# A change to a kernel

A Trainium2 kernel in raw Bass. Each change is traced through the code before it is run; then its result is given, and at the end why.

## The inputs

From the reference program:

~~~python
D_MODEL = 2048
BATCH = 1
SEQ = 512
DEPTH = 1
DEC_BATCH = 8
DEC_SEQ = 8
PAST_LEN = 4096
PAGE_SIZE = 128
H_RET = 4
DK_RET = 128
DV_RET = 256
H_GLA = 4
DK_GLA = 128
DV_GLA = 256
GLA_RANK = 16
GLA_TEMP = 16.0
D_MIX = H_RET * DV_RET + H_GLA * DV_GLA
CHUNK = 64
ROPE_BASE = 10000.0
PEER_HEADS = 8
PEER_NKEYS = 128
PEER_DQ = 256
PEER_TOPK = 16
PEER_BLOCK = 128
N_EXPERTS = PEER_NKEYS * PEER_NKEYS
EPS = 1e-6
IN_SPLITS = (H_RET * DK_RET, H_RET * DK_RET, H_RET * DV_RET, H_RET * DV_RET,
             H_GLA * DK_GLA, H_GLA * DK_GLA, H_GLA * DV_GLA, H_GLA * DV_GLA, GLA_RANK)
D_IN = sum(IN_SPLITS)
IN_CUTS = tuple(int(c) for c in np.cumsum(IN_SPLITS)[:-1])
kernel_name = "hymba_retnet_gla_peer_step"
_drawn_inputs = setup_inputs
def setup_inputs(seed: int = 0) -> dict:
    key = jax.random.key(seed)
    ks = jax.random.split(key, 20)
    n = jax.random.normal
    f32 = jnp.float32
    return {
        "x_prompt": n(ks[0], (BATCH, SEQ, D_MODEL), f32),
        "x_sample": n(ks[1], (DEC_BATCH, DEC_SEQ, D_MODEL), f32),
        "state_ret": 0.5 * n(ks[2], (DEPTH, DEC_BATCH, H_RET, DK_RET, DV_RET), f32),
        "state_gla": 0.5 * n(ks[3], (DEPTH, DEC_BATCH, H_GLA, DK_GLA, DV_GLA), f32),
        "w_norm_mix": 1.0 + 0.01 * n(ks[4], (DEPTH, D_MODEL), f32),
        "w_in": n(ks[5], (DEPTH, D_MODEL, D_IN), f32) * D_MODEL ** -0.5,
        "w_gla_a2": n(ks[6], (DEPTH, GLA_RANK, H_GLA * DK_GLA), f32) * GLA_RANK ** -0.5,
        "b_gla_a": 0.1 * n(ks[7], (DEPTH, H_GLA * DK_GLA), f32),
        "gn_ret_w": 1.0 + 0.01 * n(ks[8], (DEPTH, H_RET, DV_RET), f32),
        "gn_ret_b": 0.01 * n(ks[9], (DEPTH, H_RET, DV_RET), f32),
        "gn_gla_w": 1.0 + 0.01 * n(ks[10], (DEPTH, H_GLA, DV_GLA), f32),
        "w_out": n(ks[11], (DEPTH, D_MIX, D_MODEL), f32) * D_MIX ** -0.5,
        "w_norm_ffn": 1.0 + 0.01 * n(ks[12], (DEPTH, D_MODEL), f32),
        "w_pq": n(ks[13], (DEPTH, D_MODEL, PEER_HEADS * PEER_DQ), f32) * D_MODEL ** -0.5,
        "sub_keys1": n(ks[14], (DEPTH, PEER_HEADS, PEER_NKEYS, PEER_DQ // 2), f32) * (PEER_DQ // 2) ** -0.5,
        "sub_keys2": n(ks[15], (DEPTH, PEER_HEADS, PEER_NKEYS, PEER_DQ // 2), f32) * (PEER_DQ // 2) ** -0.5,
        "u_tab": n(ks[16], (DEPTH, N_EXPERTS, D_MODEL), f32) * D_MODEL ** -0.5,
        "v_tab": 0.5 * n(ks[17], (DEPTH, N_EXPERTS, D_MODEL), f32),
        "w_norm_final": 1.0 + 0.01 * n(ks[18], (D_MODEL,), f32),
    }
def setup_inputs(seed=0):
    import zlib
    import numpy as np
    out = dict(_drawn_inputs(seed))
    spreads = {}
    factors = {'gn_ret_w': 131.441,
     'gn_ret_b': 123.162,
     'gn_gla_w': 130.406,
     'w_norm_final': 182.834,
     'w_norm_ffn': 34.981}
    for name, (base, spread) in spreads.items():
        noise = np.random.default_rng([zlib.crc32(name.encode()), seed]).standard_normal(out[name].shape)
        drawn = base * np.exp(spread * noise) if base else spread * noise
        out[name] = __import__('jax').numpy.asarray(drawn.astype(out[name].dtype))
    for name, factor in factors.items():
        out[name] = (out[name] * factor).astype(out[name].dtype)
    return out
~~~

## The kernel

This version passes the check below. Parts that the changes do not touch are left out, as marked.

~~~python
import math
from contextlib import ExitStack
import numpy as np
import concourse.bass as bass
from concourse import mybir
F32 = mybir.dt.float32
F32R = mybir.dt.float32r
U32 = mybir.dt.uint32
ALU = mybir.AluOpType
ACT = mybir.ActivationFunctionType
AX = mybir.AxisListType
P = 128
D = 2048
KT = D // P
SEQ, NSEQ, LSEQ = 512, 8, 8
NSMP = NSEQ * LSEQ
TILES = SEQ // P + 1
PTILES = TILES - 1
TP = TILES * P
PAST = 4096
EPS = 1e-6
H, DK, DV = 4, 128, 256
RANK, TEMP = 16, 16.0
PROJ = 2 * (2 * H * DK + 2 * H * DV)
NB = 512
KQ = 4
# ... lines 27 to 41 left out
PLAIN = 3
# ... lines 43 to 52 left out
class Steps:
    def __init__(self, eng, sem):
        self.eng, self.sem, self.base, self.n, self.offset = eng, sem, 0, 0, 0
# ... lines 56 to 64 left out
def bcast(ap, axis, count):
    shape = list(ap.shape)
    shape.insert(axis, count)
    return ap.unsqueeze(axis).broadcast_to(shape)
class Alloc:
    def __init__(self, nc, ctx, name):
        self.nc, self.ctx, self.name, self.sems = nc, ctx, name, []
        ctx.callback(self.clear)
    def clear(self):
        for sem in self.sems:
            self.nc.gpsimd.sem_clear(sem)
        self.nc.all_engine_barrier()
    def sb(self, name, shape, dt=F32):
        return self.ctx.enter_context(self.nc.sbuf_tensor(f"{self.name}_{name}", shape, dt))
    def ps(self, name, shape):
        return self.ctx.enter_context(self.nc.psum_tensor(f"{self.name}_{name}", shape, F32))
    def sem(self, name):
        self.sems.append(self.ctx.enter_context(self.nc.semaphore(f"{self.name}_{name}")))
        return self.sems[-1]
    def gpsimd_dma_sem(self, name):
        return self.nc.alloc_semaphore(f"{self.name}_{name}")
def newton_rsqrt(nc, dve, out, mean, root, tmp):
    dve(nc.vector.reciprocal(out, root))
    dve.wait()
    dve(nc.vector.tensor_tensor(tmp, out, out, ALU.mult))
    dve.wait()
    dve(nc.vector.tensor_tensor(tmp, tmp, mean, ALU.mult))
    dve.wait()
    dve(nc.vector.tensor_scalar(tmp, tmp, -0.5, 1.5, ALU.mult, ALU.add))
    dve.wait()
    dve(nc.vector.tensor_tensor(out, out, tmp, ALU.mult))
    dve.wait()
def project(nc, name, ident, ident_dram, src, w_dram, dst, w_col_dram=None, late=False, squares=None, row=None, small=None,
            residual=None, dense=None, first=False, own=None, held=None, then=None, rstd_all=None, un=None, u_units=None):
    blocks, ks = w_dram.shape[0] if own is None else PLAIN, KT // KQ
    scaled = squares is not None and residual is None
    with ExitStack() as ctx:
        a = Alloc(nc, ctx, name)
        if own is not None:
            hi, lo = own.hi, own.lo
        elif dense is None:
            hi, lo = (a.sb(f"rows_{p}", [P, KT, cols], F32R) for p, cols in (("hi", TP), ("lo", SEQ)))
# ... lines 107 to 114 stand in the diff
        acc = [a.ps(f"acc{t}", [P, NB]) for t in range(TILES)]
        turn = [a.ps(f"turn{b}", [P, 4, P]) for b in range(3)]
        begun = held if first else own
# ... lines 118 to 133 stand in the diff
            row_stored = a.gpsimd_dma_sem("row_stored")
        if small is not None:
            sraw = X[1][:]
            shi, slo = (w[0][:].rearrange("p k n -> p (k n)") for w in (whi, wlo))
# ... lines 138 to 142 left out
            small_in, small_hi, small_lo, small_done, small_copied, small_summed, small_scaled, small_stored, diag_set = (
                a.sem(f"small_{s}") for s in ("in", "hi", "lo", "done", "copied", "summed", "scaled", "stored", "diag"))
        if residual is not None:
            rstep, squared, meaned, rooted, dstep = (a.sem(s) for s in ("rstep", "squared", "meaned", "rooted", "dstep"))
            ss, mean, root, tmp = (a.sb(s, [P, 16])[:, 0:TILES] for s in ("ss", "mean", "root", "tmp"))
# ... lines 148 to 170 left out
        def _(sp):
# ... lines 172 to 209 left out
            if un is not None:
                for n in range(2):
                    sp.wait_ge(lo_done, KQ * (blocks - 1) + n + 1)
                    un.load(sp, n, n, u_units, n)
        if row is not None:
            @block.gpsimd
            def _(pool):
                pool.wait_ge(normed, 1)
                pool.dma_start(row[0], X[0][:]).then_inc(row_stored, 16)
                pool.wait_ge(normed, TILES)
                for x in range(2):
                    pool.dma_start(row[1, x * NSMP:(x + 1) * NSMP, :], X[PTILES % 2][0:NSMP, :]).then_inc(row_stored, 16)
                pool.wait_ge(row_stored, 48)
        @block.scalar
        def _(act):
            def root_of_mean(t):
                R, at = tile_rows(t), slice(t, t + 1)
# ... lines 227 to 232 stand in the diff
                k4 = slice(4 * b, 4 * b + 4)
                if w_col_dram is None:
                    nc.scalar.copy(hi_at(t, k4, R), turn[g % 3][:, :, 0:R]).then_inc(rows_hi, 1)
                    return
                if g == 0:
                    act.wait_ge(w_col_in, 16)
                for k in range(4):
                    ins = nc.scalar.activation(hi_at(t, 4 * b + k, R), turn[g % 3][:, k, 0:R], ACT.Copy,
                                               scale=w_col[:, 4 * b + k:4 * b + k + 1])
                ins.then_inc(rows_hi, 1)
            def split_hi(blk, q):
                act.wait_ge(raw_in[q], 16 * (blk + 1))
                if q < KQ - 1:
                    wait(act, unit_done, (KQ - 1) * (blk - 1) + q + 1)
                else:
                    wait(act, bank_done, TILES * blk)
                nc.scalar.copy(whi[q][:], raw[q][:]).then_inc(hi_done, 1)
# ... lines 250 to 252 left out
            def evacuate(blk, t):
                if t == PTILES:
                    act.wait_ge(bank_done, TILES * blk + t + 1)
                    wait(act, staged, TILES * blk)
                    nc.scalar.copy(low_half[:], acc[t][NSMP:P, :]).then_inc(low_copied, 1)
                elif residual is None:
                    act.wait_ge(bank_done, TILES * blk + t + 1)
                    wait(act, stored[t], 16 * blk)
                    if late:
                        if isinstance(blk, int) and blk == 0:
                            act.wait_ge(normed, t + 1)
                        nc.scalar.activation(stage[t][:], acc[t][:], ACT.Copy, scale=rstd[:, t:t + 1]).then_inc(staged, 1)
                    else:
                        nc.scalar.copy(stage[t][:], acc[t][:]).then_inc(staged, 1)
                act.wait_ge(staged, TILES * blk + t + 1)
                act.dma_start(dst[t * P:(t + 1) * P, bass.ds(blk * NB, NB)], stage[t][:]).then_inc(stored[t], 16)
                if residual is not None:
                    nc.scalar.activation(resid[t][:], stage[t][:], ACT.Square,
                                         accum_out=squares[:, blk, t:t + 1]).then_inc(squared, 1)
                    act.wait_ge(squared, TILES * blk + t + 1)
                    if blk < blocks - 1:
                        load_residual(blk + 1, t)
            if ident_dram is not None:
                act.dma_start(ident[:], ident_dram).then_inc(ident_in, 16)
# ... lines 277 to 289 stand in the diff
            for t in range(1, TILES):
                for b in range(4):
                    split_rows_hi(t, b)
                if late:
                    act.wait_ge(x_in[t % 2], 16 * (t // 2 + 1))
                    root_of_mean(t)
                evacuate(0, t - 1)
            split_hi(1, 0)
            evacuate(0, PTILES)
            def block(blk):
                for q in range(1, KQ):
                    split_hi(blk, q)
                split_hi(blk + 1, 0)
                evacuate_all(blk, evacuate)
            middle(act, block)
            for q in range(1, KQ):
                split_hi(blocks - 1, q)
            if small is not None:
                act.wait_ge(small_in, 16)
                act.wait_ge(unit_done, (KQ - 1) * (blocks - 1) + 1)
                nc.scalar.copy(shi, sraw).then_inc(small_hi, 1)
                for n in range(2):
                    act.wait_ge(raw_in[n], 16 * (blocks + 1))
                    act.wait_ge(unit_done, (KQ - 1) * (blocks - 1) + n + 2)
                    nc.scalar.copy(own.whi[n][:], raw[n][:]).then_inc(own.hi_done, 1)
                act.wait_ge(small_done, 1)
                nc.scalar.copy(sstage[:, 0:SEQ], half[0][0:RANK, :]).then_inc(small_copied, 1)
                nc.scalar.copy(slow, half[1][0:RANK, NSMP:P]).then_inc(small_copied, 1)
# ... lines 318 to 327 stand in the diff
                act.wait_ge(small_stored, 16)
        @block.vector
        def _(vec):
            dve = Steps(vec, dstep) if w_col_dram is not None or residual is not None else None
            def norm_late(t):
                R, at = tile_rows(t), slice(t, t + 1)
                vec.wait_ge(squared, t + 1)
                nc.vector.tensor_scalar(mean[0:R, at], ss[0:R, at], 1.0 / D, EPS, ALU.mult, ALU.add).then_inc(meaned, 1)
                vec.wait_ge(meaned, t + 1)
# ... lines 337 to 350 stand in the diff
                nc.vector.tensor_scalar(X[t % 2][0:R, :], X[t % 2][0:R, :], rstd[0:R, at], None, ALU.mult).then_inc(normed, 1)
            def split_rows_lo(t, b):
                g, R = 4 * t + b, tile_rows(t)
                vec.wait_ge(rows_hi, g + 1)
                k4 = slice(4 * b, 4 * b + 4)
                if w_col_dram is None:
                    nc.vector.tensor_tensor(lo_at(t, k4), turn[g % 3][:, :, 0:R], hi_at(t, k4, R).bitcast(F32),
                                            ALU.subtract).then_inc(rows_lo, 1)
                    return
                for k in range(4):
                    kk = 4 * b + k
                    ins = nc.vector.scalar_tensor_tensor(lo_at(t, kk), turn[g % 3][:, k, 0:R], w_col[:, kk:kk + 1],
                                                         hi_at(t, kk, R).bitcast(F32), ALU.mult, ALU.subtract)
                ins.then_inc(rows_lo, 1)
            def split_lo(blk, q):
                vec.wait_ge(hi_done, KQ * blk + q + 1)
                nc.vector.tensor_tensor(wlo[q][:], raw[q][:], whi[q][:].bitcast(F32), ALU.subtract).then_inc(lo_done, 1)
            def add_halves(blk, t):
# ... lines 369 to 378 left out
                nc.vector.tensor_scalar(stage[t][0:NSMP, :], stage[t][0:NSMP, :], rstd[0:NSMP, t:t + 1], None,
                                        ALU.mult).then_inc(staged, 1)
            def add_residual(blk, t):
                R = tile_rows(t)
                vec.wait_ge(bank_done, TILES * blk + t + 1)
                vec.wait_ge(resid_in[t], 16 * (blk + 1))
                wait(vec, stored[t], 16 * blk)
                if t < PTILES:
                    nc.vector.tensor_tensor(stage[t][:], acc[t][:], resid[t][:], ALU.add).then_inc(staged, 1)
                    return
                vec.wait_ge(low_copied, blk + 1)
                nc.vector.tensor_tensor(low_half[:], low_half[:], resid[t][0:R, :], ALU.add).then_inc(rstep, 1)
                vec.wait_ge(rstep, blk + 1)
# ... lines 392 to 407 stand in the diff
            for t in range(1, TILES):
                for b in range(4):
                    split_rows_lo(t, b)
                if scaled and t + 1 < TILES:
                    scale(t + 1)
                if late:
                    norm_late(t)
                finish_tile(0, t - 1)
            split_lo(1, 0)
            finish_tile(0, PTILES)
            def block(blk):
                for q in range(1, KQ):
# ... lines 420 to 425 left out
            if small is not None:
# ... lines 427 to 432 left out
                nc.vector.tensor_tensor(slo, sraw, shi.bitcast(F32), ALU.subtract).then_inc(small_lo, 1)
                for n in range(2):
                    vec.wait_ge(own.hi_done, n + 1)
                    nc.vector.tensor_tensor(own.wlo[n][:], raw[n][:], own.whi[n][:].bitcast(F32),
                                            ALU.subtract).then_inc(own.lo_done, 1)
                vec.wait_ge(small_copied, 2)
                nc.vector.tensor_tensor(sstage[:, SEQ:SEQ + NSMP], half[1][0:RANK, 0:NSMP], slow, ALU.add).then_inc(small_summed, 1)
                nc.vector.tensor_tensor(sstage[:, 0:SEQ], sstage[:, 0:SEQ], turn[2][0:RANK].rearrange("p a b -> p (a b)"),
                                        ALU.mult).then_inc(small_scaled, 1)
# ... lines 442 to 450 stand in the diff
                g, R = 4 * t + b, tile_rows(t)
                if b == 0:
                    if scaled:
                        pe.wait_ge(normed, t + 1)
                    else:
                        pe.wait_ge(x_in[t % 2], 16 * (t // 2 + 1))
                wait(pe, rows_lo, g - 2)
                for k in range(4):
                    ins = nc.tensor.transpose(turn[g % 3][:, k, 0:R], X[t % 2][0:R, (4 * b + k) * P:(4 * b + k + 1) * P],
                                              ident[0:R, 0:R])
                ins.then_inc(turned, 1)
            def products(blk, q, t):
                if q == 0:
                    wait(pe, staged, TILES * (blk - 1) + t + 1)
                for k in range(ks):
                    kk = q * ks + k
                    first, end = kk == 0, kk == KT - 1
# ... lines 468 to 502 left out
            for t in range(TILES):
                for q in range(KQ):
                    pe.wait_ge(lo_done, q + 1)
# ... lines 506 to 508 left out
                        turn_rows(t + 1, q)
            middle(pe, steady)
            steady(blocks - 1)
def evacuate_all(blk, tile):
# ... lines 513 to 528 stand in the diff
    ks = KT // KQ
    blocks = w_dram.shape[0] - PLAIN
    gated0 = blocks - 4
# ... lines 532 to 538 stand in the diff
        a = Alloc(nc, ctx, name)
        hi, lo, rstd = own.hi, own.lo, own.rstd
        raw, raw_in = held.raw, own.raw_in
        whi, wlo = own.whi, own.wlo
        stage = [a.sb(f"stage{s}", [P, NB]) for s in range(3)]
        on = [a.sb(f"on{s}", [P, NB]) for s in range(2)]
        low_half = a.sb("low_half", [NSMP, NB])
# ... lines 546 to 551 left out
        at, at_s = a.sb("at", [P, 2, P]), a.sb("at_s", [NSMP, 2, NSMP])
        S = a.sb("S", [P, 2, DV])
# ... lines 554 to 564 left out
        sq, var, root, inv, tmp, sdec = (a.sb(n, [P, 2]) for n in ("sq", "var", "root", "inv", "tmp", "sdec"))
# ... lines 566 to 583 left out
        X = a.ps("X", [P, 4 * P])
        sc, zo = X[:, 0:2 * P], X[0:NSMP, 2 * P:4 * P]
        O = a.ps("O", [P, 2, DV])
        hi_done, lo_done = own.hi_done, own.lo_done
        unit_done, bank_done, low_copied, halved, silued, staged = (
            a.sem(s) for s in ("unit_done", "bank_done", "low_copied", "halved", "silued", "staged"))
# ... lines 590 to 596 left out
        q_masked, k_masked, squared, var_made, root_made, mixed, s_mixed, half_turned = (
            a.sem(s) for s in ("q_masked", "k_masked", "squared", "var_made", "root_made", "mixed",
                               "s_mixed", "half_turned"))
        dstep, astep = a.sem("dstep"), a.sem("astep")
# ... lines 601 to 603 left out
        s8_out = [a.gpsimd_dma_sem(f"s8_out{s}") for s in range(2)]
# ... lines 605 to 662 left out
        def wait_unit(eng, n):
            if n % KQ == KQ - 1:
                wait(eng, bank_done, TILES * (n // KQ + 1))
            elif n >= 0:
                wait(eng, unit_done, (KQ - 1) * (n // KQ) + n % KQ + 1)
# ... lines 668 to 670 left out
        def store_landed(eng, e):
            eng.wait_ge(stored[e % 3], 16 * (e // 3 + 1))
        @block.sync
        def _(sp):
# ... lines 675 to 724 left out
            def store(blk, t):
                e, R = TILES * blk + t, rows(t)
                sp.wait_ge(staged, e + 1)
                at_ = slice(t * P, t * P + R)
# ... lines 729 to 734 stand in the diff
                if e - 2 >= TILES * gated0:
                    sp.wait_ge(staged, e - 1)
                if t == SMP:
                    sp.wait_ge(s_stored, 16 * (g + 1))
                else:
                    sp.wait_ge(out_stored[t % 2], 16 * (2 * g + t // 2 + 1))
                sp.dma_start(on[e % 2][0:R, :], normed[t * P:t * P + R, g * NB:(g + 1) * NB]).then_inc(on_in[e % 2], 16)
# ... lines 742 to 777 left out
            for slot in range(SLOTS + 6):
                n, t = divmod(slot, TILES)
                if t == 0 and 0 < n < units:
                    load(n + 2)
                for back in (2, 5):
# ... lines 783 to 797 stand in the diff
        @block.gpsimd
        def _(pool):
            def move_in(k):
                s, group, h = k % 2, k // H, k % H
                wait(pool, s8_out[s], 16 * (k // 2))
                pool.dma_start(S8[s], states[group][:, h].rearrange("b d v -> d b v")).then_inc(s8_in[s], 16)
            def move_out(k):
                s, group, h = k % 2, k // H, k % H
                pool.wait_ge(t_used, t_at["head", k, 3] + 1)
                pool.dma_start(new_states[1][group][:, h].rearrange("b d v -> d b v"), S8[s]).then_inc(s8_out[s], 16)
# ... lines 808 to 834 left out
        def _(act):
            step = Steps(act, astep)
            def split_hi(n):
                act.wait_ge(raw_in[n % 2], 16 * (PLAIN + n // 2 + 1))
                wait_unit(act, n - 2)
                nc.scalar.copy(whi[n % 2][:], raw[n % 2][:]).then_inc(hi_done, 1)
# ... lines 841 to 892 left out
            def squares(m):
# ... lines 894 to 913 left out
            def mixer(slot):
# ... lines 915 to 946 left out
                if s == 7:
                    if i > 0:
                        squares(m)
                    if m + 1 < INST:
                        log_of_z(m + 1)
            for slot in range(SLOTS + 5):
                n, t = divmod(slot, TILES)
                mixer(slot)
                blk, te = evicted_at(slot - 1)
                if blk is not None:
                    evict(blk, te)
                blk, te = evicted_at(slot - 4)
                if blk is not None and blk >= gated0 and te == SMP:
# ... lines 960 to 965 stand in the diff
            tt, mult, sub = nc.vector.tensor_tensor, ALU.mult, ALU.subtract
            stt, ts = nc.vector.scalar_tensor_tensor, nc.vector.tensor_scalar
            def split_lo(n):
                vec.wait_ge(hi_done, n + 1)
                tt(wlo[n % 2][:], raw[n % 2][:], whi[n % 2][:].bitcast(F32), sub).then_inc(lo_done, 1)
            def add_halves(blk):
                e = TILES * blk + SMP
                x = stage[e % 3][0:NSMP, :]
                vec.wait_ge(low_copied, blk + 1)
                wait(vec, stored[e % 3], 16 * (e // 3))
                tt(x, acc[SMP][0:NSMP, :], low_half[:], ALU.add).then_inc(halved, 1)
                if blk < gated0:
                    vec.wait_ge(halved, blk + 1)
                    ts(x, x, rstd[0:NSMP, SMP:SMP + 1], None, mult).then_inc(staged, 1)
# ... lines 980 to 1060 left out
            def decay_args(m):
# ... lines 1062 to 1072 left out
                D = seg(t, "D").rearrange("p (b s j) -> p b s j", s=4, j=BLK)
# ... lines 1074 to 1092 left out
            def weigh(m):
# ... lines 1094 to 1098 left out
                D = seg(t, "D").rearrange("p (b s j) -> p b s j", s=4, j=BLK)
                qs, ks_ = qkT[:, 0:2, cols], qkT[:, 2:4, cols]
                scale = DK ** -0.5
# ... lines 1102 to 1137 left out
            def mask_head(k):
                group, h = k // H, k % 2
                first = TILES * (k // 2)
# ... lines 1141 to 1283 left out
            for slot in range(SLOTS + 6):
# ... lines 1285 to 1288 left out
                blk, te = evicted_at(slot - 1)
                if blk is not None:
                    if te == SMP:
                        add_halves(blk)
                    elif blk >= gated0:
                        gate(blk, te)
                blk, te = evicted_at(slot - 5)
                if blk is not None and blk >= gated0 and te == SMP:
# ... lines 1297 to 1302 stand in the diff
            def products(n, t):
                q, blk, s = n % KQ, n // KQ, n % 2
                if q == 0:
                    if t == SMP:
                        wait(pe, halved, blk)
                    else:
                        wait(pe, staged, TILES * (blk - 1) + t + 1)
                at_ = slice(t * P, (t + 1) * P)
                for k in range(ks):
                    kk = q * ks + k
                    begin, end = kk == 0, kk == KT - 1
                    mm(acc[t][:], hi[:, kk, at_], whi[s][:, k, :], start=begin, stop=False)
# ... lines 1315 to 1351 left out
            def scores_g(m):
# ... lines 1353 to 1356 left out
                D = seg(t, "D").rearrange("p (h g s j) -> p h g s j", h=2, s=4, j=BLK)
# ... lines 1358 to 1395 left out
            def out_head(k):
                first, h = TILES * (k // 2), k % 2
# ... lines 1398 to 1457 left out
def constants():
# ... lines 1459 to 1465 left out
    scale = DK ** -0.5
    def masks(L, n):
# ... lines 1468 to 1472 left out
        k = np.exp((L - 1 - i % L)[None, :] * lg[:, None]) * scale
# ... lines 1474 to 1481 left out
    out = dict(ident=np.eye(P), rope=rope, mask_r=mask_r, mask_rs=mask_rs, qdec=qdec, qdec_s=qdec_s, kdec=kdec,
               kdec_s=kdec_s, causal=ok, causal_s=ok_s, keep=keep.reshape(P, -1), keep_s=keep_s.reshape(P, -1),
               seq_cols=np.broadcast_to(seq[None], (P, NSEQ, NSMP)), seq_rows=seq.T,
# ... lines 1485 to 1498 stand in the diff
            self.raw_in.append(a.sem(f"raw_in{s}"))
    def turn_to(self, first, per):
        self.first, self.per = first, per
    def all_done(self, m):
        return self.first + self.per * m
    def slot(self, n, s):
        return n % U_RAW if isinstance(n, int) and n < NKEYS else s
    def load(self, eng, n, s, table, at):
        wait(eng, self.lo_done, n + 1 - U_RAW if isinstance(n, int) and n < NKEYS else n - 1)
        s = self.slot(n, s)
        eng.dma_start(self.raw[s][:].rearrange("p a b -> p (a b)"),
                      table[bass.ds(at, 1)].rearrange("a p x -> (a p) x")).then_inc(self.raw_in[s], 16)
    def split_hi(self, act, n, s):
        raw = self.slot(n, s)
        act.wait_ge(self.raw_in[raw], filled(n, s))
        wait(act, self.done, self.all_done(n - self.first - 1))
        self.nc.scalar.copy(self.hi[s][:], self.raw[raw][:]).then_inc(self.hi_done, 1)
    def split_lo(self, vec, n, s):
        vec.wait_ge(self.hi_done, n + 1)
        self.nc.vector.tensor_tensor(self.lo[s][:], self.raw[self.slot(n, s)][:], self.hi[s][:].bitcast(F32),
                                     ALU.subtract).then_inc(self.lo_done, 1)
    def ready(self, pe, n):
        pe.wait_ge(self.lo_done, n + 1)
    def high(self, pe, n):
        pe.wait_ge(self.hi_done, n + 1)
# ... lines 1524 to 1533 left out
    at = bass.ds(c, 1)
    sp.dma_start(big[0][:, 0:CH * ND], hidden[at].rearrange("c p a t -> (c p) (a t)")).then_inc(w_in, 16)
    sp.dma_start(big[1][:, 0:CH * ND], G[at].rearrange("c p g a t -> (c p) (g a t)")).then_inc(w_in, 16)
def experts_hidden(nc, name, c, ident, un, big, w_in, u_units, v_units, h_hi, h_lo, hidden, queries, keys, u_rows, h_rows, h_weight, expert_ids, dots, gates0, G):
# ... lines 1538 to 1558 left out
        at, of = n - first_gate, after_gates - first_gate
        return range(groups * at // of, groups * (at + 1) // of)
    with ExitStack() as ctx:
# ... lines 1562 to 1595 left out
        chosen, back, kept, dstep, ready_, ids_set = (
            a.sem(x) for x in ("chosen", "back", "kept", "dstep", "ready", "ids_set"))
        seconds_off = a.sem("seconds_off")
        seconds_hot, firsts_hot, made, staged, row_used, carried, dot_gelu, weighted = (
# ... lines 1600 to 1604 left out
        def _(sp):
# ... lines 1606 to 1645 left out
        def _(pool):
# ... lines 1647 to 1658 left out
        def _(pe):
# ... lines 1660 to 1714 left out
        def _(act):
# ... lines 1716 to 1723 left out
            def keep(t):
                act.wait_ge(back, t - 1)
                for n, x in enumerate(choices):
# ... lines 1727 to 1729 left out
                    else:
                        nc.scalar.copy(x, tg[:, n, :]).then_inc(kept, 1)
            def seconds_hots(k):
# ... lines 1733 to 1738 left out
                nc.scalar.activation(h, h, ACT.Relu, bias=1.0, scale=-1.0).then_inc(seconds_hot, 1)
            def stage_gates(k):
                per = GT // B
                x, at = (k // per) % 2, B * (k % per)
                if k % per == 0:
                    wait(act, g_stored[x], 16 * (k // (2 * per)))
                if k == 0:
# ... lines 1746 to 1755 stand in the diff
                for k in gate_groups(n):
                    seconds_hots(k)
                act.wait_ge(un.done, n + 1)
                wait(act, hid_stored[s], 8 * (n - s))
# ... lines 1760 to 1779 left out
        def _(vec):
# ... lines 1781 to 1890 left out
            def dot(g):
                vec.wait_ge(row_in[g % U_ROWS], 16 * (g // U_ROWS + 1))
                r = row[g % U_ROWS]
                v.tensor_tensor_reduce(r[:], r[:], h_row[g % 3 // 2][:], 1.0, 0.0, mult, ALU.add,
                                       dots[:, g:g + 1]).then_inc(row_used, 1)
            def firsts_hots(k):
                wait(vec, made, k - 1)
                for x in range(B):
                    at = B * k + x
                    v.tensor_scalar(hot[0][B * (k % 2) + x], iota[:], firsts[:, at:at + 1], gates[:, at:at + 1], ALU.is_equal,
# ... lines 1901 to 1907 stand in the diff
                if t is not None:
                    route(t, j)
                if n == 14:
# ... lines 1911 to 1921 left out
class Gathers:
    def __init__(self, nc, a, table, expert_ids, per):
        self.nc, self.table, self.ids, self.per = nc, table, expert_ids, per
        self.row = [a.sb(f"row{s}", [P, D]) for s in range(ROWS)]
        self.id = [a.sb(f"id{j}", [P, 1], U32) for j in range(per)]
        self.row_in = [a.gpsimd_dma_sem(f"row_in{s}") for s in range(ROWS)]
        self.ids_set, self.row_used, self.carried = a.sem("ids_set"), a.sem("row_used"), a.sem("gather_carried")
# ... lines 1929 to 1939 left out
def outputs(nc, name, un, big, w_in, v_units, hidden, G, v_rows, expert_ids, dots, acc, accg, sums, X, early):
    mult = ALU.mult
    HC = CH // 2
    with ExitStack() as ctx:
# ... lines 1944 to 1961 left out
        def _(sp):
# ... lines 1963 to 1979 left out
        def _(pool):
# ... lines 1981 to 1991 left out
        def _(act):
# ... lines 1993 to 2008 left out
        def _(vec):
# ... lines 2010 to 2021 left out
            def add(i, s, j, b):
# ... lines 2023 to 2063 left out
        def _(pe):
# ... lines 2065 to 2099 left out
def finish(nc, name, ident, sums, w_row, acc, accg, X, y):
    with ExitStack() as ctx:
        a = Alloc(nc, ctx, name)
        X = {0: accg[0], 1: X, 2: a.sb("x2", [P, D]), 3: a.sb("x3", [P, D]), PTILES: accg[1]}
        W = a.sb("w", [P, D])
        junk, half = a.sb("junk", [P, D]), a.sb("half", [NSMP, D])
        mean, root, rstd, tmp, ss = (a.sb(n, [P, TILES]) for n in ("mean", "root", "rstd", "tmp", "ss"))
        bank = [a.ps(f"t{b}", [P, 4, P]) for b in range(8)]
        loaded = [a.sem(f"loaded{t}") for t in (2, 3)]
        w_in, turned, summed, squared, meaned, rooted, done, stored, dstep, half_added, moved = (
# ... lines 2110 to 2114 left out
        def _(sp):
# ... lines 2116 to 2124 left out
        def _(pe):
# ... lines 2126 to 2133 left out
        def _(act):
# ... lines 2135 to 2149 left out
        def _(vec):
            v, d = nc.vector, Steps(vec, dstep)
            def add(t):
# ... lines 2153 to 2179 left out
def build(nc, x, w, consts, keys, tables, states, outs):
    def scratch(name, shape):
        return nc.dram_tensor(name, shape, F32, kind="Internal").ap()
    proj, alr = scratch("proj", (TP, PROJ - 2 * H * DV)), scratch("alr", (RANK, SEQ + NSMP))
    normed = scratch("normed", (TP, D))
    mix, sums = scratch("mix", (TP, D)), scratch("sums", (TP, D))
    queries, h_rows = scratch("queries", (TP, D)), scratch("h_rows", (2, P, D))
    hidden, G = scratch("hidden", (NCH, P, CH, ND)), scratch("gate_mat", (NCH, P, NG, CH, GT))
    with ExitStack() as ctx:
        def sb(name, shape, dt=F32, on=ctx):
            return on.enter_context(nc.sbuf_tensor(name, shape, dt))
        ident, squares = sb("ident", [P, P]), sb("squares", [P, D // NB, TILES])
# ... lines 2192 to 2203 stand in the diff
                                outs["states"], normed, mix)
            project(nc, "out_proj", ident, None, mix, w["out"], sums, squares=squares, residual=x, first=True, held=held,
                    then=(ahead, w["pq"]), rstd_all=rstd_all)
            expert_ids, gates0, dots = (ctx.enter_context(nc.sbuf_tensor(name, [P, NGATHER], dt, side="right"))
                                        for name, dt in (("expert_ids", U32), ("gates0", F32), ("dots", F32)))
            rows = ctx.enter_context(ExitStack())
            dense = [rows.enter_context(nc.sbuf_tensor(f"dense_{p}", [P, KT, ND], F32R, side="right")) for p in ("hi", "lo")]
# ... lines 2211 to 2217 stand in the diff
        acc, accg = sb("acc", [P, KT, ND]), [sb(f"accg{x}", [P, D]) for x in range(2)]
        X, early = sb("sums1", [P, D]), shared.sem("sums_early")
        outputs(nc, "outputs", un, big, w_in, tables["v_units"], hidden, G, tables["v_rows"], expert_ids, dots, acc, accg, sums, X, early)
        finish(nc, "finish", ident, sums, w["norm_final"], acc, accg, X, outs["y"])
def kernel(**inputs):
# ... lines 2223 to 2225 left out
    g = {k: np.asarray(v) for k, v in inputs.items()}
# ... lines 2227 to 2231 left out
        return nc.dram_tensor(name, shape, F32, kind="ExternalOutput").ap()
    def blocks(m):
# ... lines 2234 to 2275 left out
~~~

## The check

Each version is built for the chip and then run in the instruction-level simulator with its race detector on. The run must end, and the outputs must be finite and agree with the reference within bounds. A version can fail by a data race, a semaphore race, a deadlock, NaN or inf, wrong values, a read of memory that it has not written, or a refusal by the build. The simulator fills memory that was never written with NaN and refuses most reads of bytes that still belong to an earlier tile.

## Change 1, to the kernel above

~~~diff
--- before.py
+++ after.py
@@ -107,8 +107,10 @@
         else:
             hi, lo = (a.sb(f"rows_{p}", [P, KT, cols], F32R) for p, cols in (("hi", 2 * P), ("lo", P)))
         raw = [held.raw[s] if held is not None and s < 2 else a.sb(f"raw{s}", [P, ks, NB]) for s in range(KQ)]
-        whi = [own.whi[s - 1] if own is not None and s in (1, 2) else a.sb(f"whi{s}", [P, ks, NB], F32R) for s in range(KQ)]
-        wlo = [own.wlo[s - 1] if own is not None and s in (1, 2) else a.sb(f"wlo{s}", [P, ks, NB], F32R) for s in range(KQ)]
+        whi = [own.whi[s - 1] if own is not None and s in (1, 2) else held.whi[s] if first and s < 2 else
+               a.sb(f"whi{s}", [P, ks, NB], F32R) for s in range(KQ)]
+        wlo = [own.wlo[s - 1] if own is not None and s in (1, 2) else held.wlo[s] if first and s < 2 else
+               a.sb(f"wlo{s}", [P, ks, NB], F32R) for s in range(KQ)]
         stage = [a.sb(f"stage{t}", [P, NB]) for t in range(TILES)]
         low_half = a.sb("low_half", [NSMP, NB])
         X = held.x if held is not None else [a.sb(f"x{s}", [P, D]) for s in range(2)]
@@ -118,16 +120,19 @@
         raw_in = [begun.raw_in[s] if begun is not None and s < 2 else a.sem(f"raw_in{s}") for s in range(KQ)]
         stored = [a.sem(f"stored{t}") for t in range(TILES)]
         x_in = [held.x_in[s] if first else a.sem(f"x_in{s}") for s in range(2)]
-        hi_done, lo_done, unit_done, bank_done, staged, low_copied, zeroed = (
-            a.sem(s) for s in ("hi_done", "lo_done", "unit_done", "bank_done", "staged", "low_copied", "zeroed"))
+        hi_done, lo_done = (held.hi_done, held.lo_done) if first else (a.sem("hi_done"), a.sem("lo_done"))
+        unit_done, bank_done, staged, low_copied, zeroed = (
+            a.sem(s) for s in ("unit_done", "bank_done", "staged", "low_copied", "zeroed"))
+        begin = 2 if first else 0
         ident_in, turned, rows_hi, rows_lo = (a.sem(s) for s in ("ident_in", "turned", "rows_hi", "rows_lo"))
         if w_col_dram is not None:
             w_col = a.sb("w_col", [P, KT])
             if not scaled:
                 ss, mean, root, tmp = (a.sb(s, [P, TILES]) for s in ("ss", "mean", "root", "tmp"))
             rstd = rstd_all if own is None else own.rstd
-            w_col_in, squared, meaned, rooted, normed, dstep = (
-                a.sem(s) for s in ("w_col_in", "squared", "meaned", "rooted", "normed", "dstep"))
+            w_col_in, squared, meaned, rooted, dstep = (
+                a.sem(s) for s in ("w_col_in", "squared", "meaned", "rooted", "dstep"))
+            normed = held.normed if scaled else a.sem("normed")
         if late:
             junk, halved = a.sb("junk", [P, D]), a.sem("halved")
         if row is not None:
@@ -227,6 +232,9 @@
                 nc.scalar.activation(junk[0:R, :], X[t % 2][0:R, :], ACT.Square, accum_out=ss[0:R, at]).then_inc(squared, 1)
                 act.wait_ge(meaned, t + 1)
                 nc.scalar.activation(root[0:R, at], mean[0:R, at], ACT.Sqrt).then_inc(rooted, 1)
+            def roots_of_means(t0, t1):
+                act.wait_ge(meaned, 1 if t0 == 0 else 2)
+                nc.scalar.activation(root[:, t0:t1], mean[:, t0:t1], ACT.Sqrt).then_inc(rooted, 1)
             def split_rows_hi(t, b):
                 g, R = 4 * t + b, tile_rows(t)
                 act.wait_ge(turned, g + 1)
@@ -277,13 +285,14 @@
             if w_col_dram is not None:
                 act.dma_start(w_col[:], w_col_dram).then_inc(w_col_in, 16)
             act.wait_ge(zeroed, 1)
-            split_hi(0, 0)
+            if not first:
+                split_hi(0, 0)
             for b in range(4):
                 split_rows_hi(0, b)
             if residual is not None:
                 for t in range(TILES):
                     load_residual(0, t)
-            for q in range(1, KQ):
+            for q in range(max(1, begin), KQ):
                 split_hi(0, q)
             if late:
                 root_of_mean(0)
@@ -318,10 +327,20 @@
                 act.wait_ge(small_copied, 2)
                 act.wait_ge(small_scaled, 2)
                 act.dma_start(small[1], sstage).then_inc(small_stored, 16)
-            evacuate_all(blocks - 1, evacuate)
+            for n in range(2):
+                if then is not None or un is not None:
+                    act.wait_ge(unit_done, (KQ - 1) * (blocks - 1) + n + 1)
+                if then is not None:
+                    act.wait_ge(then[0].raw_in[n], 16)
+                    nc.scalar.copy(whi[n][:], raw[n][:]).then_inc(then[0].hi_done, 1)
+                if un is not None:
+                    un.split_hi(act, n, n)
+            for t in range(TILES):
+                evacuate(blocks - 1, t)
+                if residual is not None and t == 2:
+                    roots_of_means(0, 2)
             if residual is not None:
-                act.wait_ge(meaned, 1)
-                nc.scalar.activation(root[:], mean[:], ACT.Sqrt).then_inc(rooted, 1)
+                roots_of_means(2, TILES)
             for t in range(TILES):
                 act.wait_ge(stored[t], 16 * blocks)
             if small is not None:
@@ -337,14 +356,18 @@
                 vec.wait_ge(rooted, t + 1)
                 newton_rsqrt(nc, dve, rstd[0:R, at], mean[0:R, at], root[0:R, at], tmp[0:R, at])
                 vec.sem_inc(normed, 1)
-            def norm_all():
-                vec.wait_ge(squared, TILES * blocks)
-                dve(nc.vector.tensor_reduce(ss[:], squares[:].rearrange("p b t -> p t b"), AX.X, ALU.add))
+            def norm_some(t0, t1):
+                at, n = slice(t0, t1), 1 if t0 == 0 else 2
+                vec.wait_ge(squared, TILES * (blocks - 1) + t1)
+                dve(nc.vector.tensor_reduce(ss[:, at], squares[:].rearrange("p b t -> p t b")[:, at, :], AX.X, ALU.add))
                 dve.wait()
-                nc.vector.tensor_scalar(mean[:], ss[:], 1.0 / D, EPS, ALU.mult, ALU.add).then_inc(meaned, 1)
-                vec.wait_ge(meaned, 1)
-                vec.wait_ge(rooted, 1)
-                newton_rsqrt(nc, dve, rstd_all[:], mean[:], root[:], tmp[:])
+                nc.vector.tensor_scalar(mean[:, at], ss[:, at], 1.0 / D, EPS, ALU.mult, ALU.add).then_inc(meaned, 1)
+                vec.wait_ge(meaned, n)
+                vec.wait_ge(rooted, n)
+                newton_rsqrt(nc, dve, rstd_all[:, at], mean[:, at], root[:, at], tmp[:, at])
+            def scale_next(t):
+                vec.wait_ge(then[0].x_in[t], 16)
+                nc.vector.tensor_scalar(X[t][:], X[t][:], rstd_all[:, t:t + 1], None, ALU.mult).then_inc(then[0].normed, 1)
             def scale(t):
                 R, at = tile_rows(t), slice(t, t + 1)
                 vec.wait_ge(x_in[t % 2], 16 * (t // 2 + 1))
@@ -392,16 +415,13 @@
                 nc.vector.tensor_tensor(stage[t][0:R, :], acc[t][0:R, :], low_half[:], ALU.add).then_inc(staged, 1)
             finish_tile = add_halves if residual is None else add_residual
             nc.vector.memset(stage[PTILES][NSMP:P, :], 0.0).then_inc(zeroed, 1)
-            if scaled:
-                scale(0)
-            split_lo(0, 0)
+            if not first:
+                split_lo(0, 0)
             if w_col_dram is not None:
                 vec.wait_ge(w_col_in, 16)
             for b in range(4):
                 split_rows_lo(0, b)
-            if scaled:
-                scale(1)
-            for q in range(1, KQ):
+            for q in range(max(1, begin), KQ):
                 split_lo(0, q)
             if late:
                 norm_late(0)
@@ -442,9 +462,20 @@
                 vec.wait_ge(small_summed, 1)
                 nc.vector.tensor_tensor(sstage[:, SEQ:SEQ + NSMP], sstage[:, SEQ:SEQ + NSMP], spread[PTILES],
                                         ALU.mult).then_inc(small_scaled, 1)
-            evacuate_all(blocks - 1, finish_tile)
+            for n in range(2):
+                if then is not None:
+                    vec.wait_ge(then[0].hi_done, n + 1)
+                    nc.vector.tensor_tensor(wlo[n][:], raw[n][:], whi[n][:].bitcast(F32), ALU.subtract).then_inc(then[0].lo_done, 1)
+                if un is not None:
+                    un.split_lo(vec, n, n)
+            for t in range(TILES):
+                finish_tile(blocks - 1, t)
+                if residual is not None and t == 2:
+                    norm_some(0, 2)
             if residual is not None:
-                norm_all()
+                for t in range(2):
+                    scale_next(t)
+                norm_some(2, TILES)
         @block.tensor
         def _(pe):
             def turn_rows(t, b):
@@ -513,16 +544,16 @@
     for t in range(TILES):
         tile(blk, t)
 class InputRows:
-    def __init__(self, a, sb):
+    def __init__(self, a, sb, whi, wlo):
         self.hi, self.lo = (sb(f"own_{p}", [P, KT, cols], F32R) for p, cols in (("hi", TP), ("lo", SEQ)))
-        self.whi = [sb(f"own_whi{s}", [P, KT // KQ, NB], F32R) for s in range(2)]
-        self.wlo = [sb(f"own_wlo{s}", [P, KT // KQ, NB], F32R) for s in range(2)]
+        self.whi, self.wlo = whi, wlo
         self.rstd = sb("own_rstd", [P, 16])[:, 0:TILES]
         self.raw_in = [a.sem(f"own_raw_in{s}") for s in range(2)]
         self.hi_done, self.lo_done = a.sem("own_hi_done"), a.sem("own_lo_done")
 class Held:
-    def __init__(self, a, name, raw, x):
-        self.raw, self.x = raw, x
+    def __init__(self, a, name, raw, whi, wlo, x):
+        self.raw, self.whi, self.wlo, self.x = raw, whi, wlo, x
+        self.hi_done, self.lo_done, self.normed = (a.sem(f"{name}_{s}") for s in ("hi_done", "lo_done", "normed"))
         self.raw_in = [a.sem(f"{name}_raw_in{s}") for s in range(2)]
         self.x_in = [a.sem(f"{name}_x_in{s}") for s in range(2)]
 def project_and_mix(nc, name, c, ident, own, held, w_dram, out_dram, proj, alr_dram, w_a2, gn, states, new_states, normed, mix):
@@ -532,7 +563,7 @@
     units = KQ * blocks
     SMP = PTILES
     INST = 4 * TILES
-    R_AT, R_LEN, G_AT, G_LEN = 2, 7, 76, 9
+    R_AT, R_LEN, G_AT, G_LEN = 4, 7, 76, 9
     COLS = 2 * DV
     QK, V = (0, 2048), (1024, 3072)
     with ExitStack() as ctx:
@@ -729,6 +760,11 @@
                 to = proj[at_, (PLAIN + blk) * NB:(PLAIN + blk + 1) * NB] if blk < gated0 else \
                     mix[at_, (blk - gated0) * NB:(blk - gated0 + 1) * NB]
                 sp.dma_start(to, stage[e % 3][0:R, :]).then_inc(stored[e % 3], 16)
+            def load_mixed(t):
+                sp.wait_ge(s8_out[t], 64)
+                for blk in range(gated0, blocks):
+                    store_landed(sp, TILES * blk + t)
+                sp.dma_start(held.x[t][:], mix[t * P:(t + 1) * P, :]).then_inc(held.x_in[t], 16)
             def load_on(blk, t):
                 g = blk - gated0
                 e, R = TILES * blk + t, rows(t)
@@ -783,15 +819,12 @@
                     blk, te = evicted_at(slot - back)
                     if blk is not None and back == (5 if te == SMP and blk >= gated0 else 2):
                         store(blk, te)
+                        if blk == blocks - 1 and te in (2, 3):
+                            load_mixed(te - 2)
                 blk, te = evicted_at(slot + 1)
                 if blk is not None and blk >= gated0:
                     load_on(blk, te)
                 mixer(slot)
-            for t in range(2):
-                sp.wait_ge(s8_out[t], 64)
-                for blk in range(gated0, blocks):
-                    store_landed(sp, TILES * blk + t)
-                sp.dma_start(held.x[t][:], mix[t * P:(t + 1) * P, :]).then_inc(held.x_in[t], 16)
             for e in range(TILES * blocks - 3, TILES * blocks):
                 store_landed(sp, e)
             sp.wait_ge(final_out, 64)
@@ -960,6 +993,10 @@
                     gate_samples(blk)
                 if t == 0 and 0 < n < units - 1:
                     split_hi(n + 1)
+            for n in range(2):
+                act.wait_ge(held.raw_in[n], 16)
+                wait_unit(act, units - 2 + n)
+                nc.scalar.copy(whi[n][:], raw[n][:]).then_inc(held.hi_done, 1)
         @block.vector
         def _(vec):
             d = Steps(vec, dstep)
@@ -1297,6 +1334,9 @@
                     gate(blk, te)
                 if t == 0 and 0 < n < units - 1:
                     split_lo(n + 1)
+            for n in range(2):
+                vec.wait_ge(held.hi_done, n + 1)
+                tt(wlo[n][:], raw[n][:], whi[n][:].bitcast(F32), sub).then_inc(held.lo_done, 1)
         @block.tensor
         def _(pe):
             mm = nc.tensor.matmul
@@ -1485,14 +1525,12 @@
                iota=np.broadcast_to(np.arange(P)[None], (P, P)))
     return {k: np.ascontiguousarray(v, dtype=f) for k, v in out.items()}
 class Units:
-    def __init__(self, nc, a, raw):
+    def __init__(self, nc, a, raw, whi, wlo):
         self.nc, self.first, self.per = nc, 0, 1
-        self.raw = [x[:].rearrange("p a b -> p (a b)").rearrange("p (k n) -> p k n", n=P) for x in raw]
+        self.raw, self.hi, self.lo = ([x[:].rearrange("p a b -> p (a b)").rearrange("p (k n) -> p k n", n=P) for x in xs]
+                                      for xs in (raw, whi, wlo))
         self.raw_in = [a.sem(f"raw_in{s}") for s in range(2)]
         self.hi_done, self.lo_done, self.done = a.sem("hi_done"), a.sem("lo_done"), a.sem("unit_done")
-    def halves(self, a):
-        self.hi = [a.sb(f"whi{s}", [P, KT, P], F32R) for s in range(2)]
-        self.lo = [a.sb(f"wlo{s}", [P, KT, P], F32R) for s in range(2)]
     def widen(self, a):
         for s in range(2, U_RAW):
             self.raw.append(a.sb(f"raw{s}", [P, KT, P]))
@@ -1746,10 +1784,10 @@
                     act.wait_ge(found, TILES)
                 act.wait_ge(made, k + 1)
                 nc.scalar.copy(stage[x][:, :, at:at + B].rearrange("p a t -> p t a"), tq[k % 2][:]).then_inc(staged, 1)
-            un.split_hi(act, 0, 0)
             for n in range(NKEYS):
                 s, (t, j) = n % 2, step_at(n)
-                un.split_hi(act, n + 1, 1 - s)
+                if n > 0:
+                    un.split_hi(act, n + 1, 1 - s)
                 if n == first_gate:
                     act.wait_ge(kept, 3 * (TILES - 2))
                     act.wait_ge(const_in, 48)
@@ -1901,7 +1939,8 @@
                                     mult).then_inc(firsts_hot, 1)
             un.split_lo(vec, 0, 0)
             for n in range(NKEYS):
-                un.split_lo(vec, n + 1, (n + 1) % 2)
+                if n > 0:
+                    un.split_lo(vec, n + 1, (n + 1) % 2)
                 if n == first_gate:
                     vec.wait_ge(kept, 3 * (TILES - 2))
                 t, j = step_at(n)
@@ -2192,12 +2231,13 @@
         rstd_all = sb("rstd_all", [P, 16])[:, 0:TILES]
         shared = Alloc(nc, ctx, "units")
         raw = [sb(f"raw{s}", [P, KT // KQ, NB]) for s in range(2)]
-        un = Units(nc, shared, raw)
+        whi, wlo = ([sb(f"{name}{s}", [P, KT // KQ, NB], F32R) for s in range(2)] for name in ("whi", "wlo"))
+        un = Units(nc, shared, raw, whi, wlo)
         with ExitStack() as early:
             tiles = [sb(f"x{s}", [P, D], F32, early) for s in range(2)]
-            held, ahead = (Held(shared, name, raw, tiles) for name in ("held", "ahead"))
+            held, ahead = (Held(shared, name, raw, whi, wlo, tiles) for name in ("held", "ahead"))
             with ExitStack() as inputs:
-                own = InputRows(shared, lambda name, shape, dt=F32: sb(name, shape, dt, inputs))
+                own = InputRows(shared, lambda name, shape, dt=F32: sb(name, shape, dt, inputs), whi, wlo)
                 project(nc, "in_proj", ident, consts["ident"], x, w["in"], proj, w_col_dram=w["norm_mix"], late=True,
                         small=(w["alr"], alr), own=own, held=held)
                 project_and_mix(nc, "mixer", consts, ident, own, held, w["in"], w["out"], proj, alr, w["a2"], w["gn"], states,
@@ -2211,7 +2251,6 @@
             project(nc, "queries", ident, None, sums, w["pq"], queries, w_col_dram=w["norm_ffn_cols"], squares=squares, row=h_rows,
                     dense=dense, first=True, held=ahead, rstd_all=rstd_all, un=un, u_units=tables["u_units"])
         with rows:
-            un.halves(shared)
             big, w_in = [shared.sb(f"big{n}", [P, NKEYS * GT]) for n in range(2)], shared.sem("w_in")
             experts_hidden(nc, "hidden", consts, ident, un, big, w_in, tables["u_units"], tables["v_units"], *dense, hidden, queries, keys, tables["u_rows"], h_rows,
                            w["norm_ffn"], expert_ids, dots, gates0, G)
~~~

### Trace

1. The diff, in order.
- `project`: `whi`/`wlo` slots 0 and 1 come from `held` when `first`. `hi_done`/`lo_done` also come from `held`, `begin` is 2, and `normed` is `held.normed` when `scaled`.
- Scalar: adds `roots_of_means`, skips splits 0 and 1 when `first`, and at the tail splits for `then` or `un`.
- Vector: `norm_some` and `scale_next` replace `norm_all`. `scale(0)`, `scale(1)` and the first low splits go, and tail splits appear.
- `InputRows`/`Held`: take shared `whi`/`wlo`. `Held` gains three semaphores.
- Mixer: `R_AT` goes from 2 to 4, `load_mixed` moves into the slot loop, and both engines split out_proj's first two units at the end.
- `Units`: takes `hi`/`lo` over shared `whi`/`wlo`, and `halves` is gone.
- `experts_hidden`: scalar loses `un.split_hi(act, 0, 0)` and the split of unit 1. Vector guards only the split in the loop by `n > 0`.
- `build`: allocates `whi`/`wlo` in the outer context.

2. Shapes and space. `whi` is `[P, 4, 512]` F32R, which is 2048 elements. The rearrangement with n=128 gives `[P, 16, 128]`, what `halves` allocated. Four tiles of 8 KiB are now outer. in_proj and the mixer used two of each under `own`, the two `first` projects allocated slots 0 and 1 themselves, and the later phases had them from `halves`. No phase visibly grows.

3. Mixer tail. Is `whi[0]` free when out_proj's unit 0 is split? `units` is a multiple of 4, so unit units-2 has q=2 and slot 0, and unit units-1 has q=3 and slot 1. `wait_unit(act, units - 2 + n)` waits for the unit_done increment of the former, then for every bank of the latter. The raw data is gated by `act.wait_ge(held.raw_in[n], 16)`. Vector follows `held.hi_done` n+1. The PE has finished the same unit by then, so `wlo[n]` is free too.

4. out_proj start. `hi_done` and `lo_done` enter at 2. Split q=2 is the next increment on each, giving 3, then q=3 gives 4. `vec.wait_ge(hi_done, KQ * blk + q + 1)` asks for 3 and 4. PE waits on `lo_done` q+1 are 1, 2, 3, 4. The counts agree, and block 1 starts at 5 as before.

5. out_proj tail. Scalar waits for unit_done at 3*(blocks-1)+n+1 before `whi[n]` changes, which is exactly unit n of the last block. `then[0].hi_done` gets 1, 2, and the low half follows it. These are `ahead`'s semaphores, so queries enters at 2 and 2.

6. Does the split root deadlock? Vector finishes tiles 0 to 2, then `norm_some(0, 2)` waits for squared at 5*(blocks-1)+2. Scalar gives that in `evacuate` of tiles 0 and 1. Vector sets meaned to 1. Scalar, after tile 2, meets `roots_of_means(0, 2)` and sets rooted to 1. Its tile 2 needs only vector's already issued `finish_tile`. The second pass uses 2 and 2. No cycle there.

7. `scale_next(t)` waits for `then[0].x_in[t]` at 16, scales X[0] and X[1] by columns 0 and 1 of `rstd_all`, both written under a preceding `dve.wait()`, provided the last step of `newton_rsqrt` waits; it ends with `dve.wait()`. `ahead.normed` becomes 2. In queries PE asks for 1 and 2, and `scale(2)`, at t=1, makes 3. Pool reads X[0] after normed 1; it was final before queries began. The sync lines that load `ahead`'s rows are left out.

8. `load_mixed` waits for `s8_out[t]` at 64 in the middle of the slot loop. Heads k=0..7 give four move-outs per slot, so 64 is the total. Whether pool's last move-outs depend on a later sync action cannot be seen, since the mixer schedule lines are left out. `R_AT` likewise stays open.

9. queries tail. `un.split_hi(act, n, n)` for n = 0, 1: the wait on `done` asks for -1 and 0, so nothing is needed of it. The unit_done wait protects `whi[n]`. Then un.hi_done is 2. On vector, `un.split_lo(vec, n, n)` brings un.lo_done to 2. Both sets of halves are complete on entry to `experts_hidden`.

10. `experts_hidden`, scalar. The pre-loop split is deleted, n=0 does nothing, and n=1 splits unit 2 into `hi[0]`, taking hi_done to 3. That count is right.

11. `experts_hidden`, vector. The context line `un.split_lo(vec, 0, 0)` is still there before the loop. Is it harmless? It waits for hi_done 1, already met, rewrites `lo[0]` from `raw[0]` and `hi[0]`, and increments lo_done from 2 to 3. The semaphores belong to `shared`, cleared only when the outer context ends, so the 2 carries over. Nothing resets it in the printed lines.

12. What does PE do? `ready(pe, 0)` is `pe.wait_ge(self.lo_done, 1)`, true on entry. PE may read `lo[0]` for unit 0 while vector rewrites it. Vector and tensor engines run their own streams, as the Trainium skill's architecture page says, and are ordered only by semaphores. The same bytes are therefore written and read with no order, even though the values are equal.

13. Later trips. Unit 2: n=1 on vector runs `split_lo(2, 0)`, taking lo_done from 3 to 4. PE's `ready` for unit 2 asks for 3, met already by the redundant split. So PE may read `lo[0]` with unit 0's remainder, or while it is being written. Unit 3 asks for 4, given by unit 2's split. Every later unit is one early. Even if some unseen PE wait covered unit 0, this offset persists through NKEYS.

14. The raw side also slips. `load` for n=U_RAW waits for lo_done 1, already met, and writes `raw[0]`, which the redundant split still reads. Later loads are released one unit early, before the low split of that raw slot has read it.

15. Would it be another class? Extra increments cannot hang a `wait_ge`. All lo_done increments come from vector in order, so no wait is met by rival increments. Values could drift by stale low halves, but the unordered accesses come first. The forecast is a data race on `un.lo[0]` or `raw[0]` near the start of `experts_hidden`. Doubt remains only about the unseen mixer schedule, which could fail earlier, by a hang.

Verdict before the run: it fails with a data race (chance of passing: 3 in 100).

### Result

The version failed with a data race.

~~~text
RaceCondition: Single-core race (core 0)
WRITE(raw0) without proper synchronization with prior op READ(raw0) which is DVE instruction #1089, but this WRITE is only synchronized with DVE instructions through #1088. The current op is SDMA packets on HWDGE queue of SP (qSPDynamicHW) engines 0,1,2,3,4,5,6,7,8,9,10,11,12,13,14,15 (#254 on engine 0).
Prior Instruction I-21254 : DVE TensorTensor wait:S[units_hi_done]>=1 out=[dt.float32r@wlo0_set:[[2048, 128], [1, 2048]]] in=[dt.float32@raw0_set:[[2048, 128], [1, 2048]], dt.float32@whi0_set:[[2048, 128], [1, 2048]]] op=AluOpType.subtract  update:S[units_lo_done]++1
Current Instruction I-10530 :  SP DMACopy wait:S[units_lo_done]>=1 out=[dt.float32@raw0_set:[[2048, 128], [1, 2048]]] in=[dt.float32@u_units_set+786432:[[2048, 128], [1, 2048]]] queue=qSPDynamicHW mode=Copy oob_is_err=True cce_op=AluOpType.bypass single_packet=False ant_dge_precooked=True  update:S[units_raw_in0]+=16
~~~

## Trying a fix

Steps 11 and 14 found it: I-21254 is the leftover `un.split_lo(vec, 0, 0)`, DVE #1089, reading `raw0`. I-10530 loads unit 3 (786432 / 262144) on `units_lo_done` 1, already reached in the queries tail; its synchronization covers only #1088. That call must go.

~~~diff
--- before.py
+++ after.py
@@ -1938,5 +1938,4 @@
                     v.tensor_scalar(hot[0][B * (k % 2) + x], iota[:], firsts[:, at:at + 1], gates[:, at:at + 1], ALU.is_equal,
                                     mult).then_inc(firsts_hot, 1)
-            un.split_lo(vec, 0, 0)
             for n in range(NKEYS):
                 if n > 0:
~~~

Without the repeated split, `lo_done` enters `experts_hidden` at 2 and unit 2 makes it 3, so `ready` and `load` again count the splits they mean, and nothing reads `raw[0]` after its reload is released. The patch adds no space and no wait. The remaining risk is a fault that the first one hid later, in the left-out lines of `experts_hidden` or in `outputs`; the mixer and both projections ran before this point. Chance of passing: 90 in 100.

The patched version passed the check.

The pass confirms that the leftover split was the fault and that the check finds no other; the patched version was not run on a chip. It cures the fault, gives up no overlap and keeps the rest of the change. In the forecast, "nothing reads `raw[0]` after its reload is released" is too broad: unit 3's own splits read it. "Both projections" is wrong too: `project` is called three times, all before `experts_hidden`. "Covers only #1088" should read "through #1088", as the message has it.

## Why change 1 failed

The deciding rule is the message's: a write needs synchronisation with the prior read. A wait on a count gives that only if every read of the buffer's old bytes comes no later than the increment that meets the count. Here unit 0's split in the queries tail met the count of 1, and the leftover split read `raw[0]` again after it. Before change 1 the same line was the first increment, so the refill's wait covered its read.

A chip is exposed too: the architecture page orders engines only by semaphores. If unit 3 lands first, `lo[0]` can become unit 3 minus unit 0's high half. The count also stays one ahead. The message's wait of 1 for unit 3 makes `U_RAW` 3, so unit 5's load (wait 3) may overwrite `raw[2]` before unit 2's low half is taken, unless a left-out wait holds it. Neither outcome was run.

The trace in hindsight. The forecast of a data race was right, and step 14 named the reported pair.

Step 14 then overreaches: "Later loads are released one unit early". Unit 4's load waits for 2, which unit 1's own split in queries gives, so it is exact. The slip starts with unit 5, whose wait of 3 comes from the redundant split.

Step 12's "the values are equal" holds only while `raw[0]` still holds unit 0, and the reported write can end that.

The PE race on `lo[0]` in steps 12 and 13 follows from `ready` as printed, but the PE's calls to it are left out and the race was not reported; the check finds none in the patched version. Steps 8 and 15 left a mixer hang open over left-out schedule lines. The patched version keeps `load_mixed` and `R_AT` 4, which settles that doubt for the check.

To carry over. When the first units of a counted pipeline are moved into an earlier phase on a shared semaphore, check that every engine drops its old start-up step. A surviving step can read a buffer that the count has already freed, and its extra increment can release later consumers and refills early.
